# A change to a kernel

A Trainium2 kernel in raw Bass. Each change is traced through the code before it is run; then its result is given, and at the end why.

## The inputs

From the reference program:

~~~python
D_MODEL = 2048
BATCH = 1
SEQ = 256
DEPTH = 1
D_INNER_A = 3 * D_MODEL // 2
HEAD_DIM_A = 64
N_HEADS_A = D_INNER_A // HEAD_DIM_A
N_GROUPS_A = 8
HEADS_PER_GROUP = N_HEADS_A // N_GROUPS_A
D_STATE_A = 128
CONV_A = 4
CHUNK = 256
CONV_DIM_A = D_INNER_A + 2 * N_GROUPS_A * D_STATE_A
D_S5 = D_MODEL // 2
S5_GROUP = 16
N_GROUPS_S5 = D_S5 // S5_GROUP
S5_STATE = 64
D_FF = 256 * ((8 * D_MODEL // 3 + 255) // 256)
CONV_FFN = 3
EPS = 1e-6
DT_MIN = 1e-3
DT_MAX = 1e-1
EIG_MAX = -1e-4
IN_COLS = D_INNER_A + CONV_DIM_A + N_HEADS_A + D_S5 + 2 * D_MODEL
kernel_name = "hybrid_ssd_s5_gated_convffn"
~~~

The reference program's inputs, by name, type and shape:

~~~text
x: float32 [1, 256, 2048]
norm_mix_w: float32 [1, 2048]
w_in: float32 [1, 2048, 13360]
conv_a_w: float32 [1, 4, 5120]
conv_a_b: float32 [1, 5120]
dt_bias: float32 [1, 48]
a_log: float32 [1, 48]
d_a: float32 [1, 48]
norm_a_w: float32 [1, 3072]
w_proj_a: float32 [1, 3072, 2048]
s5_lam_re: float32 [1, 64, 64]
s5_lam_im: float32 [1, 64, 64]
s5_log_dt: float32 [1, 64]
s5_b_re: float32 [1, 64, 64, 16]
s5_b_im: float32 [1, 64, 64, 16]
s5_c_re: float32 [1, 64, 16, 64]
s5_c_im: float32 [1, 64, 16, 64]
s5_d: float32 [1, 1024]
w_s5_glu: float32 [1, 1024, 4096]
w_out: float32 [1, 2048, 2048]
norm_ffn_w: float32 [1, 2048]
w_up: float32 [1, 2048, 11264]
conv_ffn_w: float32 [1, 3, 11264]
conv_ffn_b: float32 [1, 11264]
w_down: float32 [1, 5632, 2048]
norm_final_w: float32 [2048]
~~~

## The kernel

This version passes the check below. Parts that the changes do not touch are left out, as marked.

~~~python
import math
from contextlib import ExitStack
import numpy as np
import concourse.bass as bass
from concourse import mybir
F32, F32R, I32 = mybir.dt.float32, mybir.dt.float32r, mybir.dt.int32
ALU, ACTF = mybir.AluOpType, mybir.ActivationFunctionType
ds = bass.ds
P = 128
L = 256
D_MODEL, D_INNER, D_S5, D_FF = 2048, 3072, 1024, 5632
HEADS, GROUPS = 48, 8
HPG = HEADS // GROUPS
HALF = HPG // 2
TPG = D_INNER // GROUPS // P
EPS, EIG_MAX = 1e-6, -1e-4
KT = D_MODEL // P
# ... lines 18 to 20 left out
ML = L + P
PHASES = {"dt": (1, 4, 1), "u": (4, 4, 2), "zx": (24, 4, 4), "bc": (8, 4, 4), "gate": (16, 4, 2),
# ... lines 23 to 37 left out
class Tally:
    def __init__(self, eng, sem):
        self.eng, self.sem, self.n, self.i, self.per, self.start = eng, sem, 0, None, 0, 0
    def enter(self, i, per, first=0):
        self.i, self.per, self.first, self.start = i, per, first, self.n
# ... lines 43 to 45 left out
    def begun(self, ins):
        ins.then_inc(self.sem, 1)
        self.n += 1
    def hold(self, but=0):
        n = self.n - but
        self.eng.wait_ge(self.sem, n if self.i is None else self.i * self.per + (n - self.first * self.per))
    def done(self, ins):
        self.begun(ins)
        self.hold()
def build_program(nc, a, out):
    ctx = ExitStack()
    with ctx:
        base = nc.sbuf_base + -nc.sbuf_base % 64
        room = nc.sbuf_usable_end - base
        K = 1024
# ... lines 61 to 67 left out
        act16 = at("act16", [P, KT, 2 * L], F32R, 48 * K)
        zx = at("zx", [P, 24, 2, L], F32, 80 * K)
# ... lines 70 to 73 left out
        gates = at("gates", [P, 32, L], F32, 128 * K)
# ... lines 75 to 96 left out
        W = 176 * K
        dec = [at(f"dec{k}", [P, HALF, ML], F32, W + k * 4608) for k in range(2)]
        xst = at("xst", [P, TPG, L], F32, W + 9216)
        xtok = at("xtok", [P, 2, HPG * 64], F32, W + 12288)
        cbm = at("cbm", [P, ML], F32, W + 15360)
        mask = at("mask", [P, ML], F32, W + 16896)
        mask_in = at("mask_in", [P, ML], F32, W + 18432)
        ident = at("ident", [P, P], F32, W + 19968)
        dtt = at("dtt", [P, 2, HEADS], F32, W + 20480)
# ... lines 106 to 121 left out
        psum = ctx.enter_context(nc.psum_tensor("psum", [P, 8, 512], F32))
        BU = [psum[:, b, :].rearrange("p (c n) -> p c n", c=2) for b in (4, 6)]
        YS5 = psum[:, 5, 0:L]
        CB, XP = psum[:, 4, 0:ML], [psum[:, 5, 0:ML], psum[:, 6, 0:ML]]
        YY = [psum[:, 7, 0:L], psum[:, 7, L:2 * L], psum[:, 4, 0:L]]
        NS = psum[:, 7, 0:L]
        DTT = psum[:, 5, 0:2 * HEADS].rearrange("p (s h) -> p s h", s=2)
        def sem(name):
            return ctx.enter_context(nc.semaphore(name))
        x_in, w_in, b_in = [[sem(f"{n}{k}") for k in range(4)] for n in ("x_in", "w_in", "b_in")]
        parm_in, s5_in, h_in, out_done, scr_w = map(sem, ("parm_in", "s5_in", "h_in", "out_done", "scr_w"))
        dec_in = [sem("dec_in0"), sem("dec_in1")]
        hi_ready, lo_ready, unit_used, hsum_ready, sum_ready = map(
            sem, ("hi_ready", "lo_ready", "unit_used", "hsum_ready", "sum_ready"))
        dve_step, act_step, pool_step, const_ready = map(sem, ("dve_step", "act_step", "pool_step", "const_ready"))
        xsq_used, xw_ready, xwhi_ready, xwlo_ready, hw_ready, hwhi_ready, hwlo_ready = map(
            sem, ("xsq_used", "xw_ready", "xwhi_ready", "xwlo_ready", "hw_ready", "hwhi_ready", "hwlo_ready"))
        xsq_ready, sq_ready, sqacc_ready, ns_ready, rs_ready, v_ready, vhi_ready, vlo_ready = map(
            sem, ("xsq_ready", "sq_ready", "sqacc_ready", "ns_ready", "rs_ready", "v_ready", "vhi_ready", "vlo_ready"))
        dtp_in, dt_in, dt_exp, dt_row, dt_T, dt_v = map(sem, ("dtp_in", "dt_in", "dt_exp", "dt_row", "dt_T", "dt_v"))
        s5_square, s5_inv, s5p_ready, u_ready, iota_ready, angm_ready = map(
            sem, ("s5_square", "s5_inv", "s5p_ready", "u_ready", "iota_ready", "angm_ready"))
        th_ready, sincos, bu_ready, ang_ready, tab_ready, x5_ready, y5_ready, cz_ready, y5_out, y5_gelu, y5_hi, y5_lo = map(
            sem, ("th_ready", "sincos", "bu_ready", "ang_ready", "tab_ready", "x5_ready", "y5_ready", "cz_ready",
                  "y5_out", "y5_gelu", "y5_hi", "y5_lo"))
        tap_ready = sem("tap_ready")
# ... lines 148 to 155 stand in the diff
        block = ctx.enter_context(nc.Block())
        def col(name, n):
            return parm[:, ds(n + PARM[name], 1)]
        def sums(g, half):
            b = 2 * (g % 2)
            return psum[:, b:b + 2, half * L:half * L + L]
        @block.sync
        def _(sp):
            for c in range(4):
                sp.dma_start(xin[:, 4 * c:4 * c + 4, :], a["x"][:, 4 * c:4 * c + 4, :]).then_inc(x_in[c], 16)
                if c == 0:
                    sp.dma_start(parm[:, :], a["parm"]).then_inc(parm_in, 16)
            for n in range(RING):
                sp.dma_start(raw[:, n, :], a["w_dt"][n]).then_inc(w_in[n], 16)
            sp.dma_start(dtp[0:HEADS, 0:2], a["dtp"]).then_inc(dtp_in, 16)
            sp.dma_start(s5in[:, :, :], a["s5_lam"]).then_inc(s5_in, 16)
            sp.dma_start(craw[:, :, :, :], a["s5_c"]).then_inc(s5_in, 16)
            for name in list(PHASES)[1:]:
                groups, quads, per = PHASES[name]
                with sp.Fori(0, groups // per) as i:
                    for j in range(per * quads):
                        n = UNIT0[name] + j
                        sp.wait_ge(lo_ready, i * (per * quads) + (n - RING + 1))
                        sp.dma_start(raw[:, n % RING, :],
# ... lines 180 to 186 left out
        def _(pool):
# ... lines 188 to 190 left out
            step.done(nc.gpsimd.memset(bz[:, :, :, :], 0.0))
# ... lines 192 to 196 left out
            def load_decay(g, half):
                rows = scr[ds(g * HPG + half * HALF, HALF), :]
                for lo, off in ((0, 0), (P, L)):
                    pool.dma_start(dec[half][:, :, off:off + L - lo],
                                   rows[:, lo:L].rearrange("(o h) n -> o h n", o=1).to_broadcast([P, HALF, L - lo])
# ... lines 202 to 207 left out
            step.done(nc.gpsimd.memset(ident[:, :], 0.0))
            nc.gpsimd.affine_select(out=ident[:, :], in_=ident[:, :], compare_op=ALU.not_equal, fill=1.0, base=0,
                                    pattern=[[-1, P]], channel_multiplier=1).then_inc(const_ready, 1)
            for m, keep in ((mask, ALU.is_gt), (mask_in, ALU.is_ge)):
                step.done(nc.gpsimd.memset(m[:, :], 1.0))
# ... lines 213 to 216 left out
            def both(to, x, c, y, op0, op1):
                step.done(G.tensor_scalar(s5p[:, 20, :], x, c, None, op0))
                step.done(G.tensor_tensor(to, s5p[:, 20, :], y, op1))
            def horner(to, x, coefs):
                step.done(G.tensor_scalar(to, x, coefs[0], None, ALU.mult))
                for c in coefs[1:]:
                    both(to, to, c, x, ALU.add, ALU.mult)
            def mul(to, x, y, op=ALU.mult):
                step.done(G.tensor_tensor(to, x, y, op))
# ... lines 226 to 230 left out
            step.done(G.tensor_scalar(s[0], s5in[:, 0, :], EIG_MAX, None, ALU.min))
            mul(s[14], s[0], s[0])
            mul(s[15], lam_im, lam_im)
            G.tensor_tensor(s[14], s[14], s[15], ALU.add).then_inc(s5_square, 1)
            step.done(G.tensor_scalar(s[1], s5in[:, 2, :], -87.0, 88.0, ALU.max, ALU.min))
            step.done(G.tensor_scalar(s[2], s[1], LOG2E, MAGIC, ALU.mult, ALU.add))
            step.done(G.tensor_scalar(s[2], s[2], MAGIC, None, ALU.subtract))
            both(s[1], s[2], -LN2_HI, s[1], ALU.mult, ALU.add)
            both(s[1], s[2], -LN2_LO, s[1], ALU.mult, ALU.add)
            horner(s[3], s[1], [1.0 / math.factorial(k) for k in range(7, 0, -1)])
            step.done(G.tensor_scalar(s5i[:, :], s[2], 127.0, 8388608.0, ALU.add, ALU.mult))
            both(s[4], s[3], 1.0, s5i[:, :].bitcast(F32), ALU.add, ALU.mult)
            mul(s[6], lam_im, s[4])
            step.done(G.tensor_scalar(s[6], s[6], 1.0 / (2 * math.pi), None, ALU.mult))
            step.done(G.tensor_scalar(s[7], s[6], MAGIC, None, ALU.add))
            step.done(G.tensor_scalar(s[7], s[7], MAGIC, None, ALU.subtract))
            mul(s[6], s[6], s[7], ALU.subtract)
            G.tensor_scalar(angle, s[6], 0.5, -0.5, ALU.min, ALU.max).then_inc(th_ready, 1)
            mul(s[5], s[0], s[4])
            step.done(G.tensor_scalar(s[5], s[5], -88.0, 1.0 / 256, ALU.max, ALU.mult))
            horner(s[8], s[5], [1.0 / math.factorial(k) for k in range(6, 0, -1)])
            for _ in range(8):
                both(s[8], s[8], 2.0, s[8], ALU.add, ALU.mult)
            step.done(G.tensor_scalar(modulus, s[8], 1.0, None, ALU.add))
            pool.wait_ge(sincos, 2)
            both(s[11], s[10], 2.0, s[10], ALU.mult, ALU.mult)
            mul(s[12], modulus, s[11])
            mul(s[12], s[8], s[12], ALU.subtract)
            mul(s[13], modulus, s[9])
            pool.wait_ge(s5_inv, 1)
            mul(s[16], s[12], s[0])
            mul(s[17], s[13], lam_im)
            mul(s[16], s[16], s[17], ALU.add)
            mul(s[16], s[16], s[15])
            mul(s[18], s[13], s[0])
            mul(s[19], s[12], lam_im)
            mul(s[18], s[18], s[19], ALU.subtract)
            mul(s[18], s[18], s[15])
            def wide(k):
                return s5p[:, k:k + 1, :].rearrange("p o j -> p j o").to_broadcast([P, S5T, 16])
            cr, ci, t0, t1 = craw[:, 0], craw[:, 1], ctmp[:, 0], ctmp[:, 1]
            mul(t0, cr, wide(16))
            mul(t1, ci, wide(18))
            mul(cfold[:, 0], t0, t1, ALU.subtract)
            mul(t0, cr, wide(18))
            mul(t1, ci, wide(16))
            step.done(G.tensor_scalar(t0, t0, -1.0, None, ALU.mult))
# ... lines 278 to 294 left out
            for n in range(2):
# ... lines 296 to 298 left out
                with pool.Fori(0, 8 - n) as i:
                    pool.wait_ge(sqacc_ready, i + (9 * n + 1))
                    pool.wait_ge(sq_ready, i + (8 * n + 1))
                    nc.gpsimd.tensor_tensor(sqacc[:, :, :], sqacc[:, :, :], sq[:, :, :],
                                            ALU.add).then_inc(sqacc_ready, 1)
        @block.scalar
        def _(act):
            step = Tally(act, act_step)
            fn = nc.scalar.activation
            def split_hi(n, ahead=0):
# ... lines 309 to 312 left out
                fn(whi[:, s, :], raw[:, s, :], ACTF.Copy).then_inc(hi_ready, 1)
            def take_hsum(g, end, gi=0, ui=0):
# ... lines 315 to 318 left out
                fn(hsum[:, tiles, :], sums(g, 1)[:, tiles, :], ACTF.Copy).then_inc(hsum_ready, 1)
            def root(count, to):
                step.done(fn(rs[:, :], NS, ACTF.Ln, bias=EPS, scale=1.0 / count))
                fn(rs[:, :], rs[:, :], ACTF.Exp, scale=-0.5).then_inc(to, 1)
# ... lines 323 to 325 left out
            def squares(c):
# ... lines 327 to 329 left out
                fn(xsq[:, c % 2], xin[:, 4 * c:4 * c + 4, :], ACTF.Square).then_inc(xsq_ready, 1)
            def weighed_hi(c):
                act.wait_ge(xw_ready, c + 1)
                fn(nw[:, 4 * c:4 * c + 4, 0:L], xin[:, 4 * c:4 * c + 4, :], ACTF.Copy).then_inc(xwhi_ready, 1)
# ... lines 334 to 349 left out
            def group_hsum(name, i, r):
                _, per, quads, u0, g0 = phase(name)
                take_hsum(g0 + r, u0 + (r + 1) * quads, i * per, i * (per * quads))
            def normed_hi(c):
                act.wait_ge(v_ready, c + 1)
                fn(act16[:, 4 * c:4 * c + 4, 0:L], xin[:, 4 * c:4 * c + 4, :], ACTF.Copy).then_inc(vhi_ready, 1)
            for r in range(4):
                for j in range(4):
                    split_hi(UNIT0["u"] + r * 4 + j + RING)
                    if r == 0 and j == 0:
                        act.wait_ge(dtp_in, 16)
                        fn(dtp[0:HEADS, 2:3], dtp[0:HEADS, 1:2], ACTF.Exp).then_inc(dt_exp, 1)
                        act.wait_ge(dt_in, 1)
                        fn(dtw[0:HEADS, 2, :], dtw[0:HEADS, 1, :], ACTF.Exp).then_inc(dt_exp, 1)
                    if r == 0 and j == 3:
                        act.wait_ge(th_ready, 1)
                        fn(s5p[:, 9, :], s5k[:, 0, :], ACTF.Sin, scale=TWO_PI).then_inc(sincos, 1)
                        fn(s5p[:, 10, :], s5k[:, 0, :], ACTF.Sin, scale=TWO_PI / 2).then_inc(sincos, 1)
# ... lines 368 to 373 left out
            def angles(tile):
                f = s5k[:, 0, ds(tile, 1)]
                step.begun(fn(ang[:, 0, :], iota[:, :], ACTF.Identity, scale=f))
                step.done(fn(ang[:, 1, :], iota[:, :], ACTF.Identity, scale=f, bias=0.25))
                fn(angm[:, :, :], ang[:, :, :], ACTF.Identity, bias=MAGIC).then_inc(angm_ready, 1)
            def sines(k, count):
                act.wait_ge(ang_ready, count)
                fn(tab[k][:, :, :], ang[:, :, :], ACTF.Sin, scale=-TWO_PI).then_inc(tab_ready, 1)
            def group_tap(name, i, r):
                _, per, quads, u0, g0 = phase(name)
                if name == "u" or name == "zx" and r % 2 == 0:
                    return
                act.wait_ge(sum_ready, i * per + (g0 + r + 1))
                act.nop(nofuse=True)
                for t in range(2):
                    if name == "zx":
                        to, q = zx[:, ds(i * 4 + (r - 1 + t), 1), 1, :], i * 4 + (r - 1 + t)
                    else:
                        to, q = bc[:, ds(i * 4 + r, 1), t, :], i * 8 + (24 + 2 * r + t)
                    ins = fn(to.rearrange("p o n -> p (o n)"), cpad[:, t, 3:3 + L], ACTF.Identity,
                             scale=col("conv_a_w", q * 4 + 3), bias=col("conv_a_b", q))
                ins.then_inc(tap_ready, 1)
            def group_silu(name, i, r):
                _, per, quads, u0, g0 = phase(name)
                if name == "u":
                    return
                if name == "zx" and r % 2 == 0:
                    act.wait_ge(sum_ready, i * per + (g0 + r + 1))
                    to = zx[:, ds(i * 4 + r, 2), 0, :]
                    fn(to, to, ACTF.Silu).then_inc(z_done, 1)
                elif name == "zx":
                    act.wait_ge(conv_done, i * 2 + (r // 2 + 1))
                    act.nop(nofuse=True)
                    to = zx[:, ds(i * 4 + (r - 1), 2), 1, :]
                    fn(to, to, ACTF.Silu).then_inc(xbc_done, 1)
                else:
                    act.wait_ge(conv_done, i * per + (12 + r + 1))
                    to = bc[:, ds(i * 4 + r, 1), :, :].rearrange("p o c n -> p (o c) n")
                    fn(to, to, ACTF.Silu).then_inc(xbc_done, 1)
            def mixer_turn(name, i, blk, prev):
                _, per, quads, u0, g0 = phase(name)
                start = prev[0] == "u"
                for r in range(per):
                    def hi(j):
                        split_hi(u0 + r * quads + j + RING, i * (per * quads))
# ... lines 419 to 421 left out
                    hi(0)
# ... lines 423 to 425 left out
                    hi(1)
# ... lines 427 to 430 left out
                    hi(2)
                    group_silu(*before)
                    hi(3)
# ... lines 434 to 436 left out
            mixer_turn("zx", 0, 0, ("u", 0, 3))
            with act.Fori(1, 6) as i:
                step.enter(i, 8, 1)
                mixer_turn("zx", i, i, ("zx", i - 1, 3))
                step.leave(6)
            mixer_turn("bc", 0, 6, ("zx", 5, 3))
            mixer_turn("bc", 1, 7, ("bc", 0, 3))
            def group_root(g):
                act.wait_ge(yns_ready, g + 1)
                root(TPG * P, yrs_ready)
            def group_hi(g):
                act.wait_ge(yv_ready, g + 1)
                fn(y_hl[:, ds(g * TPG, TPG), 0:L], zx[:, ds(g * TPG, TPG), 1, :], ACTF.Copy).then_inc(yhi_ready, 1)
            def gate_turn(i, prev):
                _, per, quads, u0, g0 = phase("gate")
                def hi(j):
                    split_hi(u0 + j + RING, i * 8)
                def decay(half):
                    act.wait_ge(scan_ready, i * 2 + (half + 1))
                    fn(dec[half][:, :, :], dec[half][:, :, :], ACTF.Exp).then_inc(exp_ready, 1)
                def stage():
                    fn(bst[:, :], bc[:, ds(i, 1), 0, :].rearrange("p o n -> p (o n)"), ACTF.Copy).then_inc(staged, 1)
                    fn(xst[:, :, :], zx[:, ds(i * TPG, TPG), 1, :], ACTF.Copy).then_inc(staged, 1)
                if prev is None:
                    group_hsum("bc", 1, 3)
                    hi(0)
                    group_tap("bc", 1, 3)
                    act.wait_ge(x5_ready, 32)
                    act.wait_ge(y5_ready, 31)
                    act.wait_ge(xbc_done, 16)
                    stage()
                    hi(1)
                    hi(2)
                    group_silu("bc", 1, 3)
                    act.wait_ge(xbc_done, 20)
# ... lines 472 to 495 stand in the diff
                step.enter(i, 1, 1)
                gate_turn(i, i - 1)
                step.leave(GROUPS)
            def proj_turn(i):
                _, per, quads, u0, g0 = phase("proj")
                start = isinstance(i, int)
                for r in range(per):
                    for j in range(quads):
                        split_hi(u0 + r * quads + j + RING, i * (per * quads))
                        if start and r == 0 and j == 0:
                            group_root(GROUPS - 1)
                        if start and r == 0 and j == 2:
                            group_hi(GROUPS - 1)
                        if j == 3:
                            if start and r == 0:
                                act.wait_ge(sum_ready, GROUP0["proj"])
                            to = gates[:, ds(i * 4 + 2 * r, 2), :]
                            fn(to, to, ACTF.Sigmoid).then_inc(ga_sig, 1)
                    if start and r == 1:
                        fn(ub[:, :, :], ub[:, :, :], ACTF.Gelu_apprx_tanh).then_inc(y5_gelu, 1)
                    take_hsum(g0 + r, u0 + (r + 1) * quads, i * per, i * (per * quads))
                    if start and r == 1:
                        act.wait_ge(y5_gelu, 1)
                        act.wait_ge(ylo_ready, 8)
                        fn(yb_hl[:, :, 0:L], ub[:, :, :], ACTF.Copy).then_inc(y5_hi, 1)
# ... lines 521 to 523 left out
            def glu_sigmoid(g):
                act.wait_ge(sum_ready, g + (GROUP0["glu"] + 1))
                fn(tsum[:, 1, :], tsum[:, 1, :], ACTF.Sigmoid).then_inc(glu_sig, 1)
            def merged_hi(g):
                act.wait_ge(m_sum, g + 1)
                fn(act16[:, ds(g, 1), 0:L], gates[:, ds(g, 1), :], ACTF.Copy).then_inc(m_hi, 1)
            def glu_turn(i, r, prev):
                _, per, quads, u0, g0 = phase("glu")
                to = gates[:, ds(i * 2 + (16 + r), 1), :]
                fn(to, to, ACTF.Sigmoid).then_inc(gb_sig, 1)
                split_hi(u0 + r * 2 + RING, i * 4)
                if prev is not None:
                    glu_sigmoid(prev)
                split_hi(u0 + r * 2 + 1 + RING, i * 4)
                if prev is not None:
                    merged_hi(prev)
                take_hsum(g0 + r, u0 + (r + 1) * 2, i * 2, i * 4)
# ... lines 541 to 547 left out
            def weighed_h_hi(g):
                act.wait_ge(hw_ready, g + 1)
                act.nop(nofuse=True)
                fn(nw[:, ds(g * 2, 2), 0:L], hw[:, :, :], ACTF.Copy).then_inc(hwhi_ready, 1)
            def residual_phase(name, n, i, r, prev=None, last=False):
                groups, quads, per = PHASES[name]
                u0, g0 = UNIT0[name], GROUP0[name]
                for j in range(quads):
                    if not (last and r == per - 1 and j >= quads - RING):
                        split_hi(u0 + r * quads + j + RING, i * (per * quads))
                    if prev is not None and j == 1:
                        weighed_h_hi(prev)
                take_hsum(g0 + r, u0 + (r + 1) * quads, i * per, i * (per * quads))
                act.wait_ge(sum_ready, i * per + (g0 + r + 1))
                act.wait_ge(sqacc_ready, i * per + (9 * n + r + 1))
                fn(sq[:, :, :], h[:, ds(i * (2 * per) + 2 * r, 2), :], ACTF.Square).then_inc(sq_ready, 1)
# ... lines 564 to 569 left out
            def ff_silu(g):
                act.wait_ge(conv2_done, g + 1)
                fn(tsum[:, 0, :], tsum[:, 0, :], ACTF.Silu).then_inc(silu2_done, 1)
            def ff_hi(g, skip=0):
                act.wait_ge(f_sum, g + 1)
                fn(ff[:, ds(g + skip, 1), 0:L], tsum[:, 0:1, :], ACTF.Copy).then_inc(f_hi, 1)
            def up_turn(i, r, prev, skip=0):
                _, per, quads, u0, g0 = phase("up")
                for j in range(4):
                    split_hi(u0 + r * 4 + j + RING, i * 8)
                    if prev is not None and j == 0:
                        ff_silu(prev)
                    if prev is not None and j == 2:
                        ff_hi(prev, skip)
                    if prev is None and j == 2:
                        act.wait_ge(ns_ready, 2)
                        root(D_MODEL, rs_ready)
                take_hsum(g0 + r, u0 + (r + 1) * 4, i * 2, i * 8)
# ... lines 588 to 605 left out
        def _(dve):
# ... lines 607 to 612 left out
            def add_halves(to, g, gi=0):
                dve.wait_ge(hsum_ready, gi + (g + 1))
                tiles = slice(0, 2 if g else 1)
                V.tensor_tensor(to, sums(g, 0)[:, tiles, :], hsum[:, tiles, :], ALU.add).then_inc(sum_ready, 1)
            def wide_rs(n):
                return rs[:, :].rearrange("p (o n) -> p o n", o=1).to_broadcast([P, n, L])
            def horner(to, x, coefs):
                step.done(V.tensor_scalar(to, x, coefs[0], None, ALU.mult))
                for c in coefs[1:]:
                    step.done(V.scalar_tensor_tensor(to, to, c, x, ALU.add, ALU.mult))
            def mul(to, x, y, op=ALU.mult):
                step.done(V.tensor_tensor(to, x, y, op))
# ... lines 625 to 647 left out
            add_halves(tsum[:, 0:1, :], 0)
            d = [dtw[0:HEADS, k, :] for k in range(7)]
            def dt_inputs():
                dve.wait_ge(sum_ready, 1)
                dve.wait_ge(rs_ready, 1)
                mul(tsum[:, 0, :], tsum[:, 0, :], rs[:, :])
                dve.wait_ge(dtp_in, 16)
                step.done(V.tensor_scalar(d[0], tsum[0:HEADS, 0, :], dtp[0:HEADS, 0:1], None, ALU.add))
                V.scalar_tensor_tensor(d[1], d[0], -1.0, d[0], ALU.mult, ALU.min).then_inc(dt_in, 1)
            def dt_quotient():
                dve.wait_ge(dt_exp, 2)
                step.done(V.tensor_scalar(d[3], d[2], 2.0, None, ALU.add))
                step.done(V.reciprocal(d[3], d[3]))
                mul(d[3], d[3], d[2])
                mul(d[4], d[3], d[3])
            def dt_series():
                horner(d[5], d[4], [1.0 / k for k in (13, 11, 9, 7, 5, 3)])
            def dt_rows():
                step.done(V.scalar_tensor_tensor(d[5], d[5], 1.0, d[3], ALU.add, ALU.mult))
                step.done(V.tensor_scalar(d[0], d[0], 0.0, None, ALU.max))
                step.done(V.scalar_tensor_tensor(d[6], d[5], 2.0, d[0], ALU.mult, ALU.add))
# ... lines 669 to 672 left out
            def normed_lo(c):
                dve.wait_ge(vhi_ready, c + 1)
                k = slice(4 * c, 4 * c + 4)
                V.tensor_tensor(act16[:, k, L:2 * L], xin[:, k, :], act16[:, k, 0:L], ALU.subtract).then_inc(vlo_ready, 1)
            def u_sums(r):
                add_halves(ub[:, 2 * r:2 * r + 2, :], GROUP0["u"] + r)
# ... lines 679 to 682 left out
            def lo(j):
                split_lo(UNIT0["u"] + j + RING)
            lo(0)
            dt_inputs()
            lo(1)
            dt_quotient()
            lo(2)
            dt_series()
            lo(3)
            dt_rows()
            lo(4)
            u_sums(0)
            normed(0)
            lo(5)
            u_scaled(0)
            lo(6)
            normed_lo(0)
            lo(7)
            dve.wait_ge(s5_square, 1)
            V.reciprocal(s5p[:, 15, :], s5p[:, 14, :]).then_inc(s5_inv, 1)
            lo(8)
            u_sums(1)
            normed(1)
            lo(9)
            u_scaled(1)
            lo(10)
            normed_lo(1)
            lo(11)
            normed(2)
            lo(12)
            u_sums(2)
            normed(3)
            lo(13)
            u_scaled(2)
            normed_lo(2)
            lo(14)
            lo(15)
# ... lines 720 to 723 left out
            sin2, cos2 = [[tab[b][:, k:k + 1, :].to_broadcast([P, 2, L]) for b in range(2)] for k in range(2)]
# ... lines 725 to 735 left out
            def s5_inputs(r, count, first):
# ... lines 737 to 739 left out
                step.begun(V.tensor_tensor(st[r % 2][:, 0, :], rot1[:, 0, :], rot2[:, 1, :], ALU.add))
                step.begun(V.tensor_tensor(st[r % 2][:, 1, :], rot1[:, 1, :], rot2[:, 0, :], ALU.subtract))
            def s5_scan(r, tile):
                step.hold()
                m = s5k[:, 1, ds(tile, 1)].to_broadcast([P, L])
                for k in range(2):
                    step.begun(V.tensor_tensor_scan(rot1[:, k, :], m, st[r % 2][:, k, :], 0.0, ALU.mult, ALU.add))
# ... lines 747 to 750 left out
            def s5_states(r):
                step.hold()
                V.tensor_tensor(st[r % 2][:, 0, :], rot2[:, 0, :], rot3[:, 1, :], ALU.subtract)
                V.tensor_tensor(st[r % 2][:, 1, :], rot2[:, 1, :], rot3[:, 0, :], ALU.add).then_inc(x5_ready, 1)
            def conv_pair(to, tile, taps, w, b, ready, tap_done=False):
                for k in range(taps - (2 if tap_done else 1), -1, -1):
                    off = 3 - (taps - 1) + k
                    for t in range(2):
                        src, q = cpad[:, t, off:off + L], tile + t
                        if k == taps - 1:
                            ins = V.tensor_scalar(to[t], src, col(w, q * taps + k), col(b, q), ALU.mult, ALU.add)
                        else:
                            if not (tap_done and k == taps - 2):
                                step.hold(but=1)
                            ins = V.scalar_tensor_tensor(to[t], src, col(w, q * taps + k), to[t], ALU.mult, ALU.add)
# ... lines 766 to 768 left out
            def s5_out(blk):
                dve.wait_ge(y5_ready, blk * 4 + 4)
                to = ub[:, ds(blk, 1), :].rearrange("p o n -> p (o n)")
                V.scalar_tensor_tensor(to, to, col("s5_d", blk), YS5, ALU.mult, ALU.add).then_inc(y5_out, 1)
            def group_sums(name, i, r):
                _, per, quads, u0, g0 = phase(name)
                if name == "u":
                    u_sums(3)
                elif name == "zx" and r % 2 == 0:
                    add_halves(zx[:, ds(i * 4 + r, 2), 0, :], g0 + r, i * per)
                else:
                    add_halves(cpad[:, :, 3:3 + L], g0 + r, i * per)
            def group_conv(name, i, r):
                _, per, quads, u0, g0 = phase(name)
                if name == "u":
                    u_scaled(3)
                if name == "u" or name == "zx" and r % 2 == 0:
                    return
                if name == "zx":
# ... lines 788 to 790 left out
                if name == "zx":
                    to = [zx[:, ds(i * 4 + (r - 1 + t), 1), 1, :].rearrange("p o n -> p (o n)") for t in range(2)]
# ... lines 793 to 796 left out
            def cpad_free(name, i, r):
                if name == "bc":
                    dve.wait_ge(conv_done, i * 4 + (12 + r + 1))
                elif name == "zx" and r % 2:
                    dve.wait_ge(conv_done, i * 2 + (r // 2 + 1))
            def mixer_turn(name, i, blk, prev):
                _, per, quads, u0, g0 = phase(name)
                start = prev[0] == "u"
                for r in range(per):
                    def lo(j):
                        split_lo(u0 + r * quads + j + RING, i * (per * quads))
# ... lines 808 to 810 left out
                    lo(0)
# ... lines 812 to 814 left out
                    lo(1)
                    group_conv(*before)
                    if r == 0 and start:
                        dve.wait_ge(dt_T, 1)
                        V.tensor_copy(dtt[:, :, :], DTT).then_inc(dt_v, 1)
                    s5_scan(r, tile)
                    lo(2)
# ... lines 822 to 834 left out
                    lo(3)
            s5_fractions(1)
            dve.wait_ge(s5p_ready, 1)
            mixer_turn("zx", 0, 0, ("u", 0, 3))
            with dve.Fori(1, 6) as i:
                step.enter(i, 4 * 8 + 2 * 5, 1)
                mixer_turn("zx", i, i, ("zx", i - 1, 3))
                step.leave(6)
            mixer_turn("bc", 0, 6, ("zx", 5, 3))
            mixer_turn("bc", 1, 7, ("bc", 0, 3))
            def group_norm(g):
                dve.wait_ge(yrs_ready, g + 1)
                for k in range(TPG):
                    x = zx[:, ds(g * TPG + k, 1), 1, :].rearrange("p o n -> p (o n)")
                    ins = V.scalar_tensor_tensor(x, x, col("norm_a", g * TPG + k), rs[:, :], ALU.mult, ALU.mult)
                ins.then_inc(yv_ready, 1)
            def group_lo(g):
                q = ds(g * TPG, TPG)
                dve.wait_ge(yhi_ready, g + 1)
                V.tensor_tensor(y_hl[:, q, L:2 * L], zx[:, q, 1, :], y_hl[:, q, 0:L],
                                ALU.subtract).then_inc(ylo_ready, 1)
            def gate_turn(i, prev):
                _, per, quads, u0, g0 = phase("gate")
                def lo(j):
                    split_lo(u0 + j + RING, i * 8)
                def scan(half):
                    dve.wait_ge(dec_in[half], i * 32 + 32)
                    for k in range(HALF):
                        ins = V.tensor_tensor_scan(dec[half][:, k, :], dec[half][:, k, :], mask[:, :], 0.0,
                                                   ALU.add, ALU.mult)
                    ins.then_inc(scan_ready, 1)
                def blocks(half):
                    dve.wait_ge(exp_ready, i * 2 + (half + 1))
# ... lines 868 to 909 stand in the diff
                dve.wait_ge(y_ready, i * 2 + 2)
                for k in range(TPG):
                    x = zx[:, ds(i * TPG + k, 1), 1, :].rearrange("p o n -> p (o n)")
                    ins = V.scalar_tensor_tensor(x, x, col("d_a", i * TPG + k), YY[k], ALU.mult, ALU.add)
# ... lines 914 to 924 stand in the diff
                _, per, quads, u0, g0 = phase("proj")
                start = isinstance(i, int)
                for r in range(per):
                    for j in range(quads):
                        split_lo(u0 + r * quads + j + RING, i * (per * quads))
                        if start and r == 0 and j == 0:
                            group_norm(GROUPS - 1)
                        if start and r == 0 and j == 2:
                            group_lo(GROUPS - 1)
                    add_halves(tsum[:, :, :], g0 + r, i * per)
                    dve.wait_ge(sum_ready, i * per + (g0 + r + 1))
                    dve.wait_ge(ga_sig, i * per + (r + 1))
                    to = gates[:, ds(i * 4 + 2 * r, 2), :]
                    mul(to, tsum[:, :, :], to)
            proj_turn(0)
            dve.wait_ge(y5_hi, 1)
            V.tensor_tensor(yb_hl[:, :, L:2 * L], ub[:, :, :], yb_hl[:, :, 0:L], ALU.subtract).then_inc(y5_lo, 1)
            with dve.Fori(1, 4) as i:
                step.enter(i, 2, 1)
                proj_turn(i)
                step.leave(4)
            def merge(g):
                gb, ga = gates[:, ds(g + 16, 1), :], gates[:, ds(g, 1), :]
                dve.wait_ge(glu_sig, g + 1)
                mul(tsum[:, 0, :], tsum[:, 0, :], tsum[:, 1, :])
                mul(tsum[:, 0:1, :], tsum[:, 0:1, :], gb)
                V.tensor_tensor(ga, ga, tsum[:, 0:1, :], ALU.add).then_inc(m_sum, 1)
            def merged_lo(g):
                dve.wait_ge(m_hi, g + 1)
                to = act16[:, ds(g, 1), :]
                V.tensor_tensor(to[:, :, L:2 * L], gates[:, ds(g, 1), :], to[:, :, 0:L], ALU.subtract).then_inc(m_lo, 1)
            def glu_turn(i, r, prev):
                _, per, quads, u0, g0 = phase("glu")
                split_lo(u0 + r * 2 + RING, i * 4)
                if prev is not None:
                    merge(prev)
                split_lo(u0 + r * 2 + 1 + RING, i * 4)
                if prev is not None:
                    merged_lo(prev)
                add_halves(tsum[:, :, :], g0 + r, i * 2)
            glu_turn(0, 0, None)
            glu_turn(0, 1, 0)
            with dve.Fori(1, 8) as i:
                step.enter(i, 4, 1)
# ... lines 969 to 989 left out
            def residual_phase(name, i, r, prev=None, last=False):
                groups, quads, per = PHASES[name]
                u0, g0 = UNIT0[name], GROUP0[name]
                for j in range(quads):
                    if not (last and r == per - 1 and j >= quads - RING):
                        split_lo(u0 + r * quads + j + RING, i * (per * quads))
                    if prev is not None and j == 0:
# ... lines 997 to 1000 left out
                    if prev is not None and j == 2 and name == "out":
# ... lines 1002 to 1004 left out
                dve.wait_ge(hsum_ready, i * per + (g0 + r + 1))
                mul(hg, hg, hsum[:, :, :], ALU.add)
                V.tensor_tensor(hg, sums(g0 + r, 0), hg, ALU.add).then_inc(sum_ready, 1)
            residual_phase("out", 0, 0)
            residual_phase("out", 0, 1, 0)
            with dve.Fori(1, 4) as i:
                step.enter(i, 2, 1)
# ... lines 1012 to 1024 left out
            def up_turn(i, r, prev, skip=0):
                _, per, quads, u0, g0 = phase("up")
                for j in range(4):
                    split_lo(u0 + r * 4 + j + RING, i * 8)
                    if prev is not None and j == 1:
                        ff_product(prev)
                    if prev is not None and j == 3:
                        ff_lo(prev, skip)
                add_halves(cpad[:, :, 3:3 + L], g0 + r, i * 2)
                dve.wait_ge(sum_ready, i * 2 + (g0 + r + 1))
                dve.wait_ge(rs_ready, 2)
                mul(cpad[:, :, 3:3 + L], cpad[:, :, 3:3 + L], wide_rs(2))
# ... lines 1037 to 1039 left out
            with dve.Fori(1, 8) as i:
                step.enter(i, 12, 1)
# ... lines 1042 to 1046 left out
            with dve.Fori(9, 22) as i:
                step.enter(i, 12, 9)
# ... lines 1049 to 1063 left out
        def _(pe):
            mm = nc.tensor.matmul
            def unit(name, r, q, act, i=0):
                groups, quads, per = PHASES[name]
                n, g = UNIT0[name] + r * quads + q, GROUP0[name] + r
                pe.wait_ge(lo_ready, i * (per * quads) + (n + 1))
                if q == 0 and g + (i * per if isinstance(i, int) else 0) >= 2:
                    pe.wait_ge(sum_ready, i * per + (g - 1))
                s, b = n % RING, 2 * (g % 2)
                for k in range(4):
                    row = 4 * q + k
                    x = act[:, row + (KT if name == "down" and row >= KT else 0), :]
                    first, last = q == 0 and k == 0, q == quads - 1 and k == 3
                    tiles = range(1 if name == "dt" else 2)
                    def cols(t):
                        return slice(k * L + t * P, k * L + t * P + P)
                    for t in tiles:
                        mm(psum[:, b + t, :], whi[:, s, cols(t)], x, start=first, stop=False)
                    for t in tiles:
                        ins = mm(psum[:, b + t, L:2 * L], wlo[:, s, cols(t)], x[:, 0:L], start=False, stop=last)
                ins.then_inc(unit_used, 1)
            def ones_sum(parts):
                for k, x in enumerate(parts):
                    ins = mm(NS, ones[:, :], x, start=k == 0, stop=k == len(parts) - 1)
                return ins
# ... lines 1089 to 1096 left out
            for q in range(4):
                pe.wait_ge(xwlo_ready, q + 1)
                unit("dt", 0, q, nw)
            for i in range(2):
                for r in range(2):
                    for q in range(4):
                        unit("u", r, q, nw, i)
# ... lines 1104 to 1114 left out
            def mixer_turn(name, i, blk, prev):
                for r in range(4):
                    pe.wait_ge(b_in[r], blk * 32 + 32)
                    for k in range(2):
                        ins = mm(BU[r % 2][:, k, :], bz[:, r, k, :],
                                 ub[:, ds(blk, 1), :].rearrange("p o n -> p (o n)"), start=True, stop=True)
                    ins.then_inc(bu_ready, 1)
                    for q in range(3):
                        if prev is None and r == 0:
                            pe.wait_ge(vlo_ready, q + 1)
                        unit(name, r, q, act16, i)
                    if r:
                        if r == 1 and prev is None:
                            pe.wait_ge(dt_v, 1)
                        if r == 1:
                            pe.wait_ge(cz_ready, blk + 1)
                        s5_product(r - 1, blk * 4 + (r - 1))
                    elif prev is not None:
                        s5_product(3, prev * 4 + 3)
                    if prev is None and r == 0:
                        pe.wait_ge(vlo_ready, 4)
                    unit(name, r, 3, act16, i)
            mixer_turn("zx", 0, 0, None)
            pe.wait_ge(u_ready, 4)
            with pe.Fori(1, 6) as i:
                mixer_turn("zx", i, i, i - 1)
# ... lines 1141 to 1149 stand in the diff
                    for k in range(HALF):
                        hd = half * HALF + k
                        y = YY[hd // 2][64 * (hd % 2):64 * (hd % 2) + 64]
                        x = slice(64 * hd, 64 * hd + 64)
                        mm(y, xtok[:, 0, x], dec[half][:, k, 0:L], start=True, stop=False)
                        ins = mm(y[:, P:L], xtok[:, 1, x], dec[half][:, k, L:ML], start=False, stop=True)
                    ins.then_inc(y_ready, 1)
                unit("gate", 0, 0, act16, i)
                if prev is not None:
                    unit("gate", 0, 1, act16, i)
                    group_squares(prev)
                else:
                    unit("gate", 0, 1, act16, i)
                    unit("gate", 0, 2, act16, i)
                    s5_product(3, 31)
                    unit("gate", 0, 3, act16, i)
                    pe.wait_ge(y5_out, 8)
                pe.wait_ge(staged, i * 2 + 2)
                c = bc[:, ds(i, 1), 1, :].rearrange("p o n -> p (o n)")
                mm(CB[:, 0:L], bst[:, 0:P], c, start=True, stop=True)
                mm(CB[:, L:ML], bst[:, P:L], c[:, P:L], start=True, stop=True).then_inc(cb_ready, 1)
                for k in range(2):
                    for t in range(TPG):
                        ins = nc.tensor.transpose(XP[k][:, t * P:t * P + P], xst[:, t, k * P:k * P + P], ident[:, :])
                ins.then_inc(xp_ready, 1)
                if prev is not None:
                    unit("gate", 0, 2, act16, i)
                    unit("gate", 0, 3, act16, i)
                unit("gate", 1, 0, act16, i)
# ... lines 1179 to 1188 stand in the diff
                gate_turn(i, i - 1)
            def plain_turn(name, i, src, ready=None, need=None):
                groups, quads, per = PHASES[name]
                for r in range(per):
                    for q in range(quads):
                        if ready is not None and r == 0:
                            pe.wait_ge(ready, need(q))
                        unit(name, r, q, src, i)
                        if name == "proj" and ready is not None and r == 0 and q == 0:
                            group_squares(GROUPS - 1)
                        if name == "up" and ready is not None and r == 0 and q == 2:
                            pe.wait_ge(sqacc_ready, 9)
                            ones_sum([sqacc[:, k, :] for k in range(2)]).then_inc(ns_ready, 1)
            for name, src, ready, need in (("proj", y_hl, ylo_ready, lambda q: (4 * q + 3) // TPG + 1),
                                           ("glu", yb_hl, y5_lo, lambda q: 1),
                                           ("out", act16, m_lo, lambda q: 4 * q + 4),
                                           ("up", nw, hwlo_ready, lambda q: 2 * q + 2),
                                           ("down", ff, f_lo, lambda q: 4 * q + 4)):
                groups, quads, per = PHASES[name]
                plain_turn(name, 0, src, ready, need)
                with pe.Fori(1, groups // per) as i:
                    plain_turn(name, i, src)
            pe.wait_ge(sqacc_ready, 17)
            for k in range(4):
# ... lines 1213 to 1229 left out
def kernel(**inputs):
# ... lines 1231 to 1235 left out
    z, x, b, c, dt, u, gate = (w_in[:, cut[k]:cut[k + 1]] for k in range(7))
# ... lines 1237 to 1243 left out
    a = {
        "x": np.ascontiguousarray(v["x"][0].reshape(L, KT, P).transpose(2, 1, 0)),
        "w_dt": _units(w_in[:, cut[4]:cut[4] + 256]), "w_u": _units(u), "w_zx": _units(_pairs(z, x, 256)),
        "w_bc": _units(_pairs(b, c)), "w_gate": _units(gate), "w_proj": _units(v["w_proj_a"][0]),
# ... lines 1248 to 1269 left out
~~~

## The check

Each version is built for the chip and then run in the instruction-level simulator with its race detector on. The run must end, and the outputs must be finite and agree with the reference within bounds. A version can fail by a data race, a semaphore race, a deadlock, NaN or inf, wrong values, a read of memory that it has not written, or a refusal by the build. The simulator fills memory that was never written with NaN and refuses most reads of bytes that still belong to an earlier tile.

## Change 1, to the kernel above

~~~diff
--- before.py
+++ after.py
@@ -148,8 +148,8 @@
         z_done, conv_done, xbc_done, staged, cb_ready, xp_ready, scan_ready, exp_ready, m_ready, y_ready = map(
             sem, ("z_done", "conv_done", "xbc_done", "staged", "cb_ready", "xp_ready", "scan_ready", "exp_ready",
                   "m_ready", "y_ready"))
-        yz_ready, ysq_ready, yns_ready, yrs_ready, yv_ready, yhi_ready, ylo_ready = map(
-            sem, ("yz_ready", "ysq_ready", "yns_ready", "yrs_ready", "yv_ready", "yhi_ready", "ylo_ready"))
+        ysum_ready, yz_ready, ysq_ready, yns_ready, yrs_ready, yv_ready, yhi_ready, ylo_ready = map(
+            sem, ("ysum_ready", "yz_ready", "ysq_ready", "yns_ready", "yrs_ready", "yv_ready", "yhi_ready", "ylo_ready"))
         ga_sig, gb_sig, glu_sig, m_sum, m_hi, m_lo, conv2_done, silu2_done, f_sum, f_hi, f_lo = map(
             sem, ("ga_sig", "gb_sig", "glu_sig", "m_sum", "m_hi", "m_lo", "conv2_done", "silu2_done", "f_sum",
                   "f_hi", "f_lo"))
@@ -472,24 +472,25 @@
                     act.wait_ge(z_done, 12)
                     decay(0)
                     hi(3)
+                    decay(1)
                 else:
                     stage()
                     hi(0)
+                    decay(0)
                     hi(1)
+                    decay(1)
                     group_root(prev)
-                    decay(0)
                     hi(2)
                     hi(3)
-                decay(1)
                 take_hsum(g0, u0 + 4, i * 2, i * 8)
-                hi(4)
                 if prev is not None:
                     group_hi(prev)
+                hi(4)
                 hi(5)
+                act.wait_ge(yz_ready, i + 1)
+                fn(zx[:, ds(i * TPG, TPG), 0, :], zx[:, ds(i * TPG, TPG), 1, :], ACTF.Square).then_inc(ysq_ready, 1)
                 hi(6)
                 hi(7)
-                act.wait_ge(yz_ready, i + 1)
-                fn(zx[:, ds(i * TPG, TPG), 0, :], zx[:, ds(i * TPG, TPG), 1, :], ACTF.Square).then_inc(ysq_ready, 1)
                 take_hsum(g0 + 1, u0 + 8, i * 2, i * 8)
             gate_turn(0, None)
             with act.Fori(1, GROUPS) as i:
@@ -868,42 +869,46 @@
                     V.tensor_tensor(dec[half][:, :, :], dec[half][:, :, :],
                                     cbm[:, :].rearrange("p (o n) -> p o n", o=1).to_broadcast([P, HALF, ML]),
                                     ALU.mult).then_inc(m_ready, 1)
-                lo(0)
+                def tokens():
+                    dve.wait_ge(cb_ready, i + 1)
+                    V.tensor_tensor(cbm[:, :], CB, mask_in[:, :], ALU.mult)
+                    dve.wait_ge(xp_ready, i + 1)
+                    for k in range(2):
+                        ins = V.tensor_tensor(
+                            xtok[:, k, :].rearrange("p (h n) -> p h n", h=HPG),
+                            XP[k].rearrange("p (h n) -> p h n", h=HPG),
+                            dtt[:, k, ds(i * HPG, HPG)].rearrange("p (h o) -> p h o", o=1).to_broadcast([P, HPG, 64]),
+                            ALU.mult)
+                    step.done(ins)
                 if prev is None:
+                    lo(0)
                     group_sums("bc", 1, 3)
                     scan(0)
                     s5_out(7)
                     group_conv("bc", 1, 3)
-                else:
-                    scan(0)
-                lo(1)
-                if prev is None:
+                    lo(1)
                     lo(2)
                     scan(1)
                     lo(3)
-                dve.wait_ge(cb_ready, i + 1)
-                V.tensor_tensor(cbm[:, :], CB, mask_in[:, :], ALU.mult)
-                dve.wait_ge(xp_ready, i + 1)
-                for k in range(2):
-                    ins = V.tensor_tensor(
-                        xtok[:, k, :].rearrange("p (h n) -> p h n", h=HPG), XP[k].rearrange("p (h n) -> p h n", h=HPG),
-                        dtt[:, k, ds(i * HPG, HPG)].rearrange("p (h o) -> p h o", o=1).to_broadcast([P, HPG, 64]),
-                        ALU.mult)
-                step.done(ins)
-                if prev is not None:
+                    tokens()
+                    blocks(0)
+                    add_halves(gates[:, ds(i * 4, 2), :], g0, i * 2)
+                    blocks(1)
+                else:
+                    scan(0)
+                    lo(0)
+                    scan(1)
+                    tokens()
+                    blocks(0)
+                    lo(1)
+                    blocks(1)
                     lo(2)
-                    scan(1)
-                blocks(0)
-                if prev is not None:
                     group_norm(prev)
+                    add_halves(gates[:, ds(i * 4, 2), :], g0, i * 2)
                     lo(3)
-                add_halves(gates[:, ds(i * 4, 2), :], g0, i * 2)
-                blocks(1)
+                    group_lo(prev)
                 lo(4)
                 lo(5)
-                if prev is not None:
-                    group_lo(prev)
-                lo(6)
                 if prev is None:
                     dve.wait_ge(xbc_done, 20)
                     dve.wait_ge(z_done, 12)
@@ -914,11 +919,16 @@
                 step.done(ins)
                 q = ds(i * TPG, TPG)
                 V.tensor_tensor(zx[:, q, 1, :], zx[:, q, 1, :], zx[:, q, 0, :], ALU.mult).then_inc(yz_ready, 1)
+                lo(6)
+                dve.wait_ge(ysq_ready, i + 1)
+                t = [zx[:, ds(i * TPG + k, 1), 0, :].rearrange("p o n -> p (o n)") for k in range(TPG)]
+                mul(t[0], t[0], t[1], ALU.add)
+                V.tensor_tensor(t[0], t[0], t[2], ALU.add).then_inc(ysum_ready, 1)
                 lo(7)
                 add_halves(gates[:, ds(i * 4 + 2, 2), :], g0 + 1, i * 2)
             gate_turn(0, None)
             with dve.Fori(1, GROUPS) as i:
-                step.enter(i, 2, 1)
+                step.enter(i, 3, 1)
                 gate_turn(i, i - 1)
                 step.leave(GROUPS)
             def proj_turn(i):
@@ -1141,9 +1151,8 @@
             with pe.Fori(0, 2) as i:
                 mixer_turn("bc", i, i + 6, i + 5)
             def group_squares(g):
-                pe.wait_ge(ysq_ready, g + 1)
-                ones_sum([zx[:, ds(g * TPG + t, 1), 0, :].rearrange("p o n -> p (o n)")
-                          for t in range(TPG)]).then_inc(yns_ready, 1)
+                pe.wait_ge(ysum_ready, g + 1)
+                ones_sum([zx[:, ds(g * TPG, 1), 0, :].rearrange("p o n -> p (o n)")]).then_inc(yns_ready, 1)
             def gate_turn(i, prev):
                 def heads(half):
                     pe.wait_ge(m_ready, i * 2 + (half + 1))
@@ -1179,10 +1188,10 @@
                 if prev is None:
                     unit("gate", 1, 1, act16, i)
                 heads(0)
-                unit("gate", 1, 2 if prev is None else 1, act16, i)
                 heads(1)
                 if prev is not None:
-                    unit("gate", 1, 2, act16, i)
+                    unit("gate", 1, 1, act16, i)
+                unit("gate", 1, 2, act16, i)
                 unit("gate", 1, 3, act16, i)
             gate_turn(0, None)
             with pe.Fori(1, GROUPS) as i:
~~~

### Trace

1. The diff in order.
   - Semaphore names: `ysum_ready` is added to the name list and to the `map`, eight names for eight strings.
   - ACT `gate_turn`, first trip: `decay(1)` directly follows `hi(3)`, with no new instruction between them.
   - ACT, later trips: the order becomes `stage, hi(0), decay(0), hi(1), decay(1), group_root(prev), hi(2), hi(3)`. It touches `dec`, `rs` and NS in bank 7.
   - ACT tail: `group_hi` precedes `hi(4)`, and the Square precedes `hi(6)`.
   - DVE: `tokens()` holds the CB (bank 4) and XP (banks 5, 6) reads. `scan(1)`, `blocks`, `group_norm`, `group_lo` and `add_halves` move, and `lo(6)` goes after `yz_ready`.
   - DVE: two adds fold three squares into one, and `step.enter(i, 3, 1)` replaces 2.
   - PE: `group_squares` waits `ysum_ready` and issues one matmul into NS.
   - PE: `heads(0)` and `heads(1)` are adjacent, and unit (1,1) follows them on later trips.

2. Does the new step count agree? A later DVE trip has `step.done(ins)` in `tokens`, `step.done(ins)` after the `d_a` products, and `mul(t[0], ...)`. That is three increments, equal to `per` = 3. The second add increments `ysum_ready` instead. `enter` stores `start` and `first`, so extra steps in trip 0 are absorbed by `n - first*per`.

3. Are the summed squares ordered? ACT waits `yz_ready >= i+1`, writes plane 0 of tiles 3i to 3i+2, and raises `ysq_ready` to i+1. DVE waits for that value. The first add is held by `step.done` before the second reads `t[0]`, and the second raises `ysum_ready`. PE waits `g+1` on it. The operands are `[128,256]` F32 in SBUF, as the earlier square tiles were. Trip 0 gives value 1 and trip 7 gives value 8, which `group_squares(7)` in proj needs. Closed by `dve.wait_ge(ysq_ready, i + 1)` and `pe.wait_ge(ysum_ready, g + 1)`.

4. Can trip 0 lock? DVE runs `tokens, blocks(0), add_halves, blocks(1), lo(4), lo(5)`. ACT runs `hi(3), decay(1), take_hsum, hi(4), hi(5)`, then waits for `yz_ready` = 1. PE issues units (1,0) and (1,1) before `heads(0)`, so the slots for j = 4 and 5 can be released. `heads(0)` and `heads(1)` need `m_ready` 1 and 2, both raised before `lo(4)`. DVE waits `y_ready >= 2`, writes yz, and only then reaches `lo(6)`, whose hi follows the Square on ACT. No cycle is visible; the bodies of `split_hi` and `split_lo` are left out.

5. Can trip 1 lock? DVE needs scans 3 and 4, then `cb_ready` 2 and `xp_ready` 2. PE reaches CB after `group_squares(0)`, which needs `ysum_ready` 1 from trip 0, and after `staged >= 4`, raised first on ACT. `decay(0)` and `decay(1)` need `scan_ready` 3 and 4, issued before `tokens`. `group_root(0)` needs `yns_ready` 1 from PE, with nothing later on DVE required. `group_norm` comes after `lo(2)`. ACT then does `hi(3)`, `take_hsum` and `group_hi`, while DVE does `add_halves, lo(3), group_lo`; these line up. Unit (1,1) waits behind both heads, but DVE raises both `m_ready` values before `lo(5)`. The last trip has the same shape.

6. Does bank 4 remain safe? CB is columns 0 to 383 and YY[2] is columns 0 to 255 of the same bank. The DVE read of old YY[2] precedes yz and `ysum_ready`, which PE has met before writing CB. The `tokens` read of CB precedes `m_ready` 2i+1, met by `heads(0)` before `heads(1)` touches YY[2]. In `xtok`, the held last write precedes both `m_ready` values on DVE. The new adjacency of the heads is harmless there.

7. What about bank 7? `NS = psum[:, 7, 0:L]`, and `YY[0]` is `psum[:, 7, 0:L]`: the same bytes. In trip i >= 1, PE writes NS in `group_squares(prev)`. ACT reads NS in `root`, `fn(rs[:, :], NS, ACTF.Ln, ...)`, and PE later overwrites it in `heads(0)`. The ACT read must finish before `heads(0)`.

8. Which line orders that now? `heads(0)` has one wait, `pe.wait_ge(m_ready, i * 2 + 1)`. DVE raises that in `blocks(0)` after `exp_ready >= 2i+1`. For i = 1: `exp_ready` 3 comes from `decay(0)`, which ACT used to issue after `group_root(0)`. Waiting for 3 therefore implied that the NS read was over. Now `decay(0)`, `hi(1)` and `decay(1)` all stand ahead of `group_root(0)`, so even `exp_ready` 4 says nothing about the Ln.

9. Does another path close it? PE waits between `group_squares(0)` and `heads(0)` in trip 1 are these:
   - `staged >= 4` comes from the first ACT instructions of the trip, before the root.
   - Units (0,2) and (0,3) use `lo_ready` from trip 0's `lo(6)` and `lo(7)`.
   - Unit (1,0) uses `lo(0)`, whose partner `hi(0)` is before the root, and its `sum_ready` wait covers only the previous turn's second group.
   
   On DVE before `blocks(0)` stand `scan(0), lo(0), scan(1), tokens`. The only wait on the root's result, `dve.wait_ge(yrs_ready, g + 1)` in `group_norm`, now follows `blocks(1)`. `xp_ready` and `cb_ready` come from PE itself. Nothing printed carries the Ln's completion to PE.

10. Can the accesses meet? ACT may be in `decay(1)` (3 x 384 elements) or later while DVE finishes `tokens` and `blocks(0)`, releasing PE. The Ln may then still be pending or running. A TensorE write and a ScalarE read of one bank and quadrant at once is a collision according to the Trainium skill's PSUM page. A late Ln would also read head outputs instead of the square sum. Engines run independent streams, so relative speed is no ordering.

11. Remaining places. `rs` is rewritten by the next root only after `ysum_ready` of a later DVE point than `group_norm`, which closes it. `dec[1]` scanned early still waits `dec_in[1]`; the pool side that reloads it is left out. `group_root(7)` in proj has no heads after it.

12. Weighing: the first trip is clean and the semaphore counts agree. From trip i = 1, the ACT read of NS and the PE write of YY[0] in bank 7 have no order, because the exps moved ahead of the root. The missing order exists on every schedule, while wrong values need a particular timing. The race detector is expected to report this pair first.

Verdict before the run: it fails with a data race (chance of passing: 6 in 100).

### Result

The version failed with a data race.

~~~text
PsumBankConflict: PSUM bank conflict (core 0): PE WRITE(psum) and the earlier Activation READ(psum) both use PSUM bank 7, partitions 0-31, and nothing orders them: the earlier instruction is Activation instruction #429 and engine PE is only synchronized with Activation instructions through #426.
Prior Instruction I-2660 : ACT Activation wait:S[yns_ready]>=R[Activation_Activation___fori_2610_i_snap_2613] out=[dt.float32@rs_100_set:[[256, 128], [1, 256]]] in=[dt.float32@psum_set+3584:[[4096, 128], [1, 256]], 0.000001, 0.0026041666666666665, 0] func=ActivationFunctionType.Ln  update:S[act_step]++1
Current Instruction I-8207 :  PE Matmult wait:S[m_ready]>=R[PE_tmp_8204] out=[dt.float32@psum_set+3584:[[4096, 64], [1, 256]]] in=[dt.float32@dec0_83_set:[[1152, 128], [1, 256]], dt.float32@xtok_86_set:[[768, 128], [1, 64]]] start_tensor_calc=True stop_tensor_calc=False tile_size=(128, 64) tile_position=(0, 0) 
~~~

## Trying a fix

Steps 7 to 9 found this. Activation #429 is the `Ln` in `group_root(prev)` reading `NS` after `yns_ready`; the PE Matmult at `psum_set+3584` is the first `YY[0]` write of `heads(0)` after `m_ready`. PE knows Activation only through #426. A `yrs_ready` wait must precede `heads(0)`.

~~~diff
--- before.py
+++ after.py
@@ -1188,4 +1188,6 @@
                 if prev is None:
                     unit("gate", 1, 1, act16, i)
+                if prev is not None:
+                    pe.wait_ge(yrs_ready, prev + 1)
                 heads(0)
                 heads(1)
~~~

`root` holds on `act_step` after the `Ln`, so the `Exp` that raises `yrs_ready` to `prev + 1` carries the end of the `NS` read to PE. The new wait cannot close a visible cycle: `group_root(prev)` needs `decay(1)`, hence `scan(1)`, and `group_squares(prev)`, all issued before `heads(0)` or independent of it. The next `Exp` follows a later PE matmul, so the count is ordered. Left-out slot and decay-load lines remain the main risk. Chance of passing: 88 in 100.

The patched version passed the check.

The pass confirms that the wait on `yrs_ready` orders the `Ln` read before `heads(0)` and that the check finds no second fault; the patched version was not run on a chip. It cures the fault and keeps the change's new order. The wait ends at the `Exp`, one instruction past the read, so `heads(0)` also waits for that `Exp`, which does not touch bank 7. The left-out slot and decay-load lines stay unread.

## Why change 1 failed

The deciding rule is that two engines touching one PSUM bank and quadrant need an order, as the Trainium skill's PSUM page has it. By that page, an overlap on a chip raises a collision error, and the colliding read mostly returns wrong data. Before the change, ACT issued `group_root(prev)` ahead of `decay(0)`, so `exp_ready`, through `blocks(0)` and `m_ready`, told PE that the read was over.

The trace in hindsight. The trace's verdict was right. Steps 7 to 9 decided it: shared bytes in bank 7, `exp_ready` 3 for i = 1 no longer implying the Ln, and no other wait reaching PE. The failing run confirms the pair of accesses, and the patched version shows that no second fault trips the check. Step 4 left the `split_hi` and `split_lo` bodies open. Step 11 left the pool's reload of `dec` open, since those lines are left out. Step 9's match of units (0,2), (0,3) and (1,0) to `lo(6)`, `lo(7)` and `lo(0)` rests on RING being 4, whose definition is not printed.

To carry over. When an instruction that raises a semaphore is moved ahead of an access that it used to follow, check whether that semaphore was the only evidence to another engine that the access had finished. In PSUM, look for this between any two engines that touch one bank and quadrant, under whatever names.
